# A change to a kernel

A Trainium2 kernel in Tile. Each change is traced through the code before it is run; then its result is given, and at the end why.

## The inputs

From the reference program:

~~~python
D_MODEL = 1024
BATCH = 1
SEQ = 1024
DEPTH = 1
DEC_BATCH = 8
DEC_SEQ = 8
PAST_LEN = 8192
PAGE_SIZE = 128
EPS = 1e-6
POOL_WINDOWS = (2, 4, 8, 16)
N_POOL_GROUPS = len(POOL_WINDOWS)
D_POOL = D_MODEL // 2
POOL_GROUP = D_POOL // N_POOL_GROUPS
POOL_BUF = max(POOL_WINDOWS) - 1
SSM_EXPAND = 2
D_INNER = SSM_EXPAND * D_MODEL
HEAD_DIM = 64
N_HEADS = D_INNER // HEAD_DIM
N_BC_GROUPS = 4
HEADS_PER_GROUP = N_HEADS // N_BC_GROUPS
D_STATE = 128
CONV_W = 4
D_XBC = D_INNER + 2 * N_BC_GROUPS * D_STATE
CHUNK = 128
N_BRANCH = 2
SPLITS = (D_POOL, 2 * D_POOL, 2 * D_POOL + D_INNER, 2 * D_POOL + D_INNER + D_XBC,
          2 * D_POOL + D_INNER + D_XBC + N_HEADS)
IN_COLS = 2 * D_POOL + D_INNER + D_XBC + N_HEADS + N_BRANCH * D_MODEL
kernel_name = "pool_ssd_gated_hybrid_step"
_drawn_inputs = setup_inputs
def setup_inputs(seed: int = 0) -> dict:
    key = jax.random.key(seed)
    ks = jax.random.split(key, 24)
    nrm = lambda k, shape, s: jax.random.normal(k, shape, jnp.float32) * s
    dt0 = jnp.exp(jax.random.uniform(ks[13], (DEPTH, N_HEADS), jnp.float32, np.log(1e-3), np.log(1e-1)))
    return {
        "x_prompt": nrm(ks[0], (BATCH, SEQ, D_MODEL), 1.0),
        "x_sample": nrm(ks[1], (DEC_BATCH, DEC_SEQ, D_MODEL), 1.0),
        "state_pool": nrm(ks[2], (DEPTH, DEC_BATCH, POOL_BUF, D_POOL), 1.0),
        "state_conv": nrm(ks[3], (DEPTH, DEC_BATCH, CONV_W - 1, D_XBC), 1.0),
        "state_ssm": nrm(ks[4], (DEPTH, DEC_BATCH, N_HEADS, HEAD_DIM, D_STATE), 0.5),
        "c_prompt": nrm(ks[5], (BATCH, D_MODEL), 1.0),
        "c_sample": nrm(ks[6], (DEC_BATCH, D_MODEL), 1.0),
        "w_ada": nrm(ks[7], (DEPTH, D_MODEL, 3 * D_MODEL), 0.5 * D_MODEL ** -0.5),
        "b_ada": nrm(ks[8], (DEPTH, 3 * D_MODEL), 0.02),
        "norm_g": 1.0 + nrm(ks[9], (DEPTH, D_MODEL), 0.05),
        "w_in": nrm(ks[10], (DEPTH, D_MODEL, IN_COLS), D_MODEL ** -0.5),
        "conv_w": nrm(ks[11], (DEPTH, CONV_W, D_XBC), CONV_W ** -0.5),
        "conv_b": nrm(ks[12], (DEPTH, D_XBC), 0.02),
        "dt_bias": dt0 + jnp.log(-jnp.expm1(-dt0)),
        "a_log": jnp.log(jax.random.uniform(ks[14], (DEPTH, N_HEADS), jnp.float32, 1.0, 16.0)),
        "d_skip": 1.0 + nrm(ks[15], (DEPTH, N_HEADS), 0.1),
        "ssm_norm_g": 1.0 + nrm(ks[16], (DEPTH, D_INNER), 0.05),
        "pool_w": nrm(ks[17], (DEPTH, N_POOL_GROUPS, POOL_GROUP, POOL_GROUP), POOL_GROUP ** -0.5),
        "pool_scale": 1.0 + nrm(ks[18], (DEPTH, D_POOL), 0.1),
        "w_pool_out": nrm(ks[19], (DEPTH, D_POOL, D_MODEL), D_POOL ** -0.5),
        "w_ssm_out": nrm(ks[20], (DEPTH, D_INNER, D_MODEL), D_INNER ** -0.5),
        "w_o": nrm(ks[21], (DEPTH, D_MODEL, D_MODEL), D_MODEL ** -0.5),
        "final_g": 1.0 + nrm(ks[22], (D_MODEL,), 0.05),
    }
def setup_inputs(seed=0):
    import zlib
    import numpy as np
    out = dict(_drawn_inputs(seed))
    spreads = {}
    factors = {'d_skip': 8.0, 'ssm_norm_g': 7.011, 'pool_scale': 5.987}
    for name, (base, spread) in spreads.items():
        noise = np.random.default_rng([zlib.crc32(name.encode()), seed]).standard_normal(out[name].shape)
        drawn = base * np.exp(spread * noise) if base else spread * noise
        out[name] = __import__('jax').numpy.asarray(drawn.astype(out[name].dtype))
    for name, factor in factors.items():
        out[name] = (out[name] * factor).astype(out[name].dtype)
    return out
~~~

## The kernel

This version passes the check below. Parts that the changes do not touch are left out, as marked.

~~~python
from contextlib import ExitStack
import concourse.bass as bass
import concourse.tile as tile
from concourse import mybir
from concourse.masks import make_identity
from concourse._compat import with_exitstack
F32 = mybir.dt.float32
F32R = mybir.dt.float32r
AF = mybir.ActivationFunctionType
# ... lines 10 to 15 stand in the diff
SEQ = 1024
NB = 8
NS = 64
T = SEQ + NS
DI = 2048
NH = 32
NG = 4
DP = 512
DX = 3072
CH = 128
NC = SEQ // CH
EPS = 1e-6
C_UP, C_ZP, C_Z, C_X, C_DT, C_G = 0, 512, 1024, 3072, 6144, 6176
BLK = ((0, 364), (364, 362), (726, 362))
WINS = (2, 4, 8, 16)
@with_exitstack
def tile_pool_ssd_step(
    ctx: ExitStack, tc: tile.TileContext,
    x_prompt, x_sample, state_pool, state_conv, state_ssm, c_prompt, c_sample,
    w_ada, b_ada, norm_g, w_in, conv_w, conv_b, dt_bias, a_log, d_skip, ssm_norm_g,
    pool_w, pool_scale, w_pool_out, w_ssm_out, w_o, final_g,
    y_prompt, y_sample, new_pool_p, new_conv_p, new_ssm_p, new_pool_s, new_conv_s, new_ssm_s,
):
    nc = tc.nc
    uid = [0]
    def nm(s):
        uid[0] += 1
# ... lines 43 to 49 stand in the diff
    psA = ctx.enter_context(tc.tile_pool(name="psA", bufs=3, space=PSUM))
    psB = ctx.enter_context(tc.tile_pool(name="psB", bufs=5, space=PSUM))
    sp_cm = tc.tile_pool(name="sp", bufs=2)
    sp = sp_cm.__enter__()
    def G(shape, dt=F32):
# ... lines 55 to 60 stand in the diff
        return psA.tile([P, 512], F32, tag="mm", name=nm("mm"))
    def const(shape, name, dt=F32):
# ... lines 63 to 69 stand in the diff
    ident = const([P, P], "ident")
    make_identity(nc, ident)
    mask = sp.tile([P, P], F32, tag="mask", name="mask", bufs=1)
    nc.gpsimd.memset(mask, 1.0)
    nc.gpsimd.affine_select(mask, mask, [[1, P]], ALU.is_ge, 0.0, base=0, channel_multiplier=-1)
    maskS = sp.tile([NS, NB, 8], F32, tag="maskS", name="maskS", bufs=1)
# ... lines 76 to 85 stand in the diff
    nc.gpsimd.memset(eps, EPS)
    rc = const([P, 15], "rc")
    for t in range(15):
        nc.gpsimd.memset(rc[:, t:t + 1], 1.0 / (t + 1))
# ... lines 90 to 126 stand in the diff
    V.tensor_copy(vT, ps[:, :44])
# ... lines 128 to 167 stand in the diff
        V.tensor_tensor(lo, t, hi.bitcast(F32), ALU.subtract)
        hh_.append(hi)
# ... lines 170 to 176 stand in the diff
            lo = wp.tile([P, 4, P], F32R, tag="wlo", name=nm("wlo"))
            act(hi[:, :, :ncols], raw[:, :, :ncols], AF.Copy)
            nc.gpsimd.tensor_tensor(lo[:, :, :ncols], raw[:, :, :ncols], hi[:, :, :ncols].bitcast(F32), ALU.subtract)
            out.append((hi, lo))
        return out
    def gemm(w, rh, rl, nk, done, ncols=P):
        for bi, (o, n) in enumerate(BLK):
            ps = PA()
            for k in range(nk):
                hi, lo = w[k // 4]
                a, b = hi[:, k % 4, :ncols], lo[:, k % 4, :ncols]
# ... lines 188 to 285 stand in the diff
            act(o15[:, 1], ps[:NS, P:2 * P], AF.Copy)
            store_(new_pool_p[0, 0, :, gi * P:(gi + 1) * P], o15[:15, 0])
            store_(new_pool_s[0, :, 7:15, gi * P:(gi + 1) * P], o15[:, 1])
            a = up
            av = us
            for l in range(L):
                st = 1 << l
                o0 = 2 * st - 1
                b = G([P, 15 + SEQ])
                bv = sm.tile([P, NB, 23], F32, tag="bv", name=nm("bv"), bufs=2)
                V.tensor_tensor(b[:, o0:], a[:, o0:15 + SEQ], a[:, o0 - st:15 + SEQ - st], ALU.add)
                V.tensor_tensor(bv[:, :, o0:], av[:, :, o0:], av[:, :, o0 - st:23 - st], ALU.add)
                a, av = b, bv
            wn = WINS[gi]
            d = G([P, T])
            V.scalar_tensor_tensor(d[:, :SEQ], a[:, 15:], 1.0 / wn, up[:, 15:], ALU.mult, ALU.subtract)
            e = sm.tile([P, 15], F32, tag="edge", name=nm("edge"), bufs=1)
            V.tensor_tensor(e[:, :wn - 1], a[:, 15:15 + wn - 1], rc[:, :wn - 1], ALU.mult)
            V.tensor_tensor(d[:, :wn - 1], e[:, :wn - 1], up[:, 15:15 + wn - 1], ALU.subtract)
            V.scalar_tensor_tensor(d[:, SEQ:].rearrange("p (b t) -> p b t", t=8), av[:, :, 15:], 1.0 / wn,
                                   us[:, :, 15:], ALU.mult, ALU.subtract)
            y = G([P, T])
            for o, n in BLK:
                ps = PB()
                mm(ps[:, :n], pwt[:, gi, :], d[:, o:o + n], start=True, stop=True)
                act(y[:, o:o + n], ps[:, :n], AF.Copy, scale=pscl[:, gi:gi + 1])
            yp_[gi] = y
        return run
    def zp_unit(gi):
        def run(w):
# ... lines 316 to 322 stand in the diff
            act(hi, y, AF.Copy)
# ... lines 324 to 347 stand in the diff
            sg = G([P, T])
            def done(o, n, ps):
                act(sg[:, o:o + n], ps[:, :n], AF.Sigmoid)
            proj(w, done)
            store_(gs_d[m], sg)
        return run
    gate_d = dr.tile([NB + 1, D], F32, tag="gate_d", name="gate_d")
    def gate_unit():
        pg = [PB(), PB()]
        for k in range(KT):
            wg = G([P, D])
            load(wg, w_ada[0, k * P:(k + 1) * P, 2 * D:3 * D])
            for half in range(2):
                mm(pg[half][:9, :], scT[:, k, :], wg[:, half * 512:half * 512 + 512], start=(k == 0), stop=(k == KT - 1))
        bg = G([NB + 1, D])
        load(bg, b_ada[0, 2 * D:3 * D].partition_broadcast(NB + 1))
        for half in range(2):
            s = slice(half * 512, half * 512 + 512)
            V.tensor_tensor(bg[:, s], bg[:, s], pg[half][:9, :], ALU.add)
# ... lines 367 to 373 stand in the diff
            load(stc, state_conv[0, :, :, mc * P:(mc + 1) * P].rearrange("b t c -> (b t) c"))
            ps = PB()
            nc.tensor.transpose(ps[:, :24], stc, ident[:24, :24])
            act(rsm[:, :, 0:3], ps[:, :24].rearrange("p (b t) -> p b t", t=3), AF.Copy)
            def done(o, n, ps):
                e = min(o + n, SEQ) - o
                act(rp[:, 3 + o:3 + o + e], ps[:, :e], AF.Copy)
                if e < n:
                    act(rsm[:, :, 3:11], ps[:, e:n].rearrange("p (b t) -> p b t", t=8), AF.Copy)
            proj(w, done)
            t27 = sm.tile([P, 27], F32, tag="t27", name=nm("t27"), bufs=2)
            nc.gpsimd.tensor_copy(t27[:, 0:3], rp[:, SEQ:SEQ + 3])
            nc.gpsimd.tensor_copy(t27[:, 3:27].rearrange("p (b t) -> p b t", t=3), rsm[:, :, 8:11])
            ps = PB()
            nc.tensor.transpose(ps[:27, :P], t27, ident)
            o27 = sm.tile([27, P], F32, tag="o27", name=nm("o27"), bufs=2)
            act(o27, ps[:27, :P], AF.Copy)
            store_(new_conv_p[0, 0, :, mc * P:(mc + 1) * P], o27[0:3])
            store_(new_conv_s[0, :, :, mc * P:(mc + 1) * P], o27[3:27])
            d = G([P, T])
            dv = d[:, SEQ:].rearrange("p (b t) -> p b t", t=8)
            V.tensor_scalar(d[:, :SEQ], rp[:, 0:SEQ], cvT[:, mc:mc + 1], cvT[:, 96 + mc:97 + mc], ALU.mult, ALU.add)
            V.tensor_scalar(dv, rsm[:, :, 0:8], cvT[:, mc:mc + 1], cvT[:, 96 + mc:97 + mc], ALU.mult, ALU.add)
            for k in range(1, 4):
                cw = cvT[:, 24 * k + mc:24 * k + mc + 1]
                V.scalar_tensor_tensor(d[:, :SEQ], rp[:, k:k + SEQ], cw, d[:, :SEQ], ALU.mult, ALU.add)
                V.scalar_tensor_tensor(dv, rsm[:, :, k:k + 8], cw, dv, ALU.mult, ALU.add)
            act(d, d, AF.Silu)
            store(d)
        return run
    xt_ = [None] * 16
# ... lines 405 to 410 left out
    def ssd_chunk(g, c):
# ... lines 412 to 414 left out
        dec = sp.tile([P, 8, P], F32, tag="dec", name=nm("dec"))
        load(dec[:S, :, :S], acs_d[8 * g:8 * g + 8, o:o + S].partition_broadcast(S))
        if c > 0:
            E2 = sp.tile([P, 4, P], F32, tag="E2", name=nm("E2"))
# ... lines 419 to 421 left out
        px = PB()
# ... lines 423 to 425 left out
        xd = sp.tile([P, 8, 64], F32, tag="xd", name=nm("xd"))
        xw = sp.tile([P, 8, 64], F32, tag="xw", name=nm("xw"), bufs=1)
        V.tensor_tensor(xd[:S], pxv, dtT[:S, c, 8 * g:8 * g + 8].unsqueeze(2).to_broadcast([S, 8, 64]), ALU.mult)
        V.tensor_tensor(xw[:S], pxv, wdT[:S, c, 8 * g:8 * g + 8].unsqueeze(2).to_broadcast([S, 8, 64]), ALU.mult)
        pb = PB()
# ... lines 431 to 436 left out
        V.tensor_tensor(cb[:S, :S], pc[:S, :S],
                        mask[:S, :S] if c < NC else maskS.rearrange("p b i -> p (b i)"), ALU.mult)
        for h in range(8):
            V.tensor_scalar(dec[:S, h, :S], dec[:S, h, :S], acT[:S, c, 8 * g + h:8 * g + h + 1], 0.0,
                            ALU.subtract, ALU.min)
        act(dec[:S, :, :S], dec[:S, :, :S], AF.Exp)
        V.tensor_tensor(dec[:S, :, :S], dec[:S, :, :S], cb[:S, :S].unsqueeze(1).to_broadcast([S, 8, S]), ALU.mult)
        pi = PB()
        for h in range(8):
            q, hh = divmod(h, 2)
            mm(pi[64 * hh:64 * hh + 64, q * S:(q + 1) * S], xd[:S, h, :], dec[:S, h, :S], start=True, stop=True)
        if c == NC:
            pn = PB()
            Bb = sp.tile([P, 8, P], F32, tag="dec", name=nm("Bb"))[:NS]
# ... lines 451 to 456 stand in the diff
                for q in range(4):
                    nc.tensor.transpose(pt[:, q * P:(q + 1) * P], h0[:, q, :], ident)
                hT = sp.tile([P, 512], F32, tag="hT", name=nm("hT"), bufs=1)
                act(hT, pt, AF.Copy)
                for q in range(4):
                    mm(pn[:, q * S + 8 * b:q * S + 8 * b + 8], hT[:, q * P:(q + 1) * P],
                       Cf[:, o + 8 * b:o + 8 * b + 8], start=True, stop=True)
                pu = PB()
                for q in range(4):
                    mm(pu[:, q * P:(q + 1) * P], xw[:S, 2 * q:2 * q + 2, :], Bb[:, b, :], start=True, stop=True)
                for q in range(4):
                    V.scalar_tensor_tensor(h0[:, q, :], h0[:, q, :], E2[:, q, 8 * b + 7:8 * b + 8],
                                           pu[:, q * P:(q + 1) * P], ALU.mult, ALU.add)
                store_(new_ssm_s[0, b, 8 * g:8 * g + 8].rearrange("(q h) p n -> (h p) q n", h=2), h0)
# ... lines 471 to 474 left out
        if c > 0:
            t = sp.tile([P, 4, P], F32, tag="yt", name=nm("yt"), bufs=1)
            V.tensor_tensor(t[:, :, :S], pn[:, :4 * S].rearrange("p (q i) -> p q i", i=S), E2[:, :, :S], ALU.mult)
            V.tensor_tensor(t[:, :, :S], pi[:, :4 * S].rearrange("p (q i) -> p q i", i=S), t[:, :, :S], ALU.add)
            ysrc = [t[:, q, :S] for q in range(4)]
        else:
            ysrc = [pi[:, q * S:(q + 1) * S] for q in range(4)]
        for q in range(4):
            xm = xt_[4 * g + q][:, o:o + S]
            V.scalar_tensor_tensor(xm, xm, Dv[:, 4 * g + q:4 * g + q + 1], ysrc[q], ALU.mult, ALU.add)
        if c < NC:
            pu = PB()
            mm(pu, bt, xw.rearrange("p h d -> p (h d)"), start=True, stop=True)
            hn = sp.tile([P, 512], F32, tag="hst", name=nm("hst"))
            if c == 0:
# ... lines 490 to 496 stand in the diff
                pt = PB()
                for q in range(4):
                    nc.tensor.transpose(pt[:, q * P:(q + 1) * P], hn[:, q * P:(q + 1) * P], ident)
                fo = sp.tile([P, 4, P], F32, tag="h0", name=nm("fo"), bufs=2)
                act(fo, pt.rearrange("p (q n) -> p q n", n=P), AF.Copy)
                store_(new_ssm_p[0, 0, 8 * g:8 * g + 8].rearrange("(q h) p n -> (h p) q n", h=2), fo)
    SPILL = (0, 1)
    mpool = []
    def M(shape=(P, T), dt=F32):
        return mpool[0].tile(list(shape), dt, tag="m", name=nm("m"))
    y_d = {m: dr.tile([P, T], F32, tag=f"y{m}", name=f"y{m}") for g in SPILL for m in range(4 * g, 4 * g + 4)}
    def spill(g):
        if g in SPILL:
            for m in range(4 * g, 4 * g + 4):
# ... lines 511 to 537 stand in the diff
        return (wcols(C_Z + m * P), z_unit(m))
    def group(g):
        o = []
        for q in range(4):
            mc = 4 * g + q
            o.append((wcols(C_X + mc * P), conv_unit(mc, put(xt_, mc))))
        o.append((wcols(C_X + (16 + g) * P), conv_unit(16 + g, put(Bt_, g))))
        o.append((wcols(C_X + (20 + g) * P), conv_unit(20 + g, put(Ct_, g))))
        return o
# ... lines 547 to 553 stand in the diff
        out, j = [], 0
        for i, u in enumerate(main):
            out.append(u)
            e = (i + 1) * len(side) // len(main)
            out += side[j:e]
            j = e
# ... lines 560 to 580 stand in the diff
    nxt = 0
    done_w = 0
    for i, (pf, run) in enumerate(units):
        if pf is not None:
            while nxt < len(widx) and nxt <= done_w + AHEAD:
                pend[widx[nxt]] = units[widx[nxt]][0]()
                nxt += 1
            done_w += 1
            run(pend.pop(i))
        else:
            run(None)
    rstd = sq_acc
    for o, n in BLK:
        ps = PB()
# ... lines 595 to 630 stand in the diff
            load(raw, w_o[0, k * P:(k + 1) * P, c])
            act(hi[:, c], raw, AF.Copy)
            V.tensor_tensor(lo[:, c], raw, hi[:, c].bitcast(F32), ALU.subtract)
# ... lines 634 to 640 stand in the diff
        ml.append(lo)
    fg = M((P, D))
    load(fg, final_g.partition_broadcast(P))
    gp_ = M((P, D))
    load(gp_, gate_d[0:1, :].squeeze(0).partition_broadcast(P))
    gsm = M((P, D))
    for b in range(NB):
        load(gsm[8 * b:8 * b + 8, :], gate_d[b + 1:b + 2, :].squeeze(0).partition_broadcast(8))
    sso = const([P, 9], "sso")
    for i in range(9):
        n = P if i < 8 else NS
        xt = M((P, D))
        load(xt[:n], x_prompt[0, i * P:(i + 1) * P, :] if i < 8 else x_sample.rearrange("b t d -> (b t) d"))
        gt = gp_ if i < 8 else gsm
        r = M((P, D))
        for half in range(2):
# ... lines 657 to 676 left out
def kernel(**inputs):
    import numpy as _np
    import concourse.bacc as _bacc
    from concourse.bass_utils import run_bass_kernel_spmd as _run
    nc = _bacc.Bacc("TRN2", target_bir_lowering=False, num_devices=1)
    arrays, args = {}, []
    for name in _INS:
        a = _np.ascontiguousarray(inputs[name])
        arrays[f"in_{name}"] = a
        args.append(nc.dram_tensor(f"in_{name}", a.shape, mybir.dt.from_np(a.dtype), kind="ExternalInput").ap())
# ... lines 687 to 693 stand in the diff
~~~

## The check

Each version is built for the chip and then run in the instruction-level simulator with its race detector on. The run must end, and the outputs must be finite and agree with the reference within bounds. A version can fail by a data race, a semaphore race, a deadlock, NaN or inf, wrong values, a read of memory that it has not written, or a refusal by the build. The simulator fills memory that was never written with NaN and refuses most reads of bytes that still belong to an earlier tile. Tile gives a tile its slot at its first write; tiles of one tag take their slots in the order in which the code first writes them, while other ready work may be reordered; a deadlock over slots is found when the kernel is built.

## Change 1, to the kernel above

~~~diff
--- before.py
+++ after.py
@@ -10,6 +10,8 @@
 ALU = mybir.AluOpType
 PSUM = bass.MemoryType.PSUM
 DRAM = bass.MemoryType.DRAM
+PRI = 0
+TCKW = dict(schedule_with_timeline_sim=True)
 P = 128
 D = 1024
 KT = D // P
@@ -43,7 +45,7 @@
         return f"{s}_{uid[0]}"
     cp = ctx.enter_context(tc.tile_pool(name="cp", bufs=1))
     hp = ctx.enter_context(tc.tile_pool(name="hp", bufs=16))
-    gp = ctx.enter_context(tc.tile_pool(name="gp", bufs=14))
+    gp = ctx.enter_context(tc.tile_pool(name="gp", bufs=13))
     wp = ctx.enter_context(tc.tile_pool(name="wp", bufs=3))
     sm = ctx.enter_context(tc.tile_pool(name="sm", bufs=2))
     dr = ctx.enter_context(tc.tile_pool(name="dr", bufs=1, space=DRAM))
@@ -55,6 +57,8 @@
         return gp.tile(shape, dt, tag="G", name=nm("G"))
     def H(shape, dt=F32R):
         return hp.tile(shape, dt, tag="H", name=nm("H"))
+    def R(shape=(P, T), dt=F32):
+        return sp.tile(list(shape), dt, tag="rp", name=nm("rp"), bufs=3)
     def PB():
         return psB.tile([P, 512], F32, tag="ps", name=nm("ps"))
     def PA():
@@ -63,7 +67,6 @@
         return cp.tile(shape, dt, tag=name, name=name)
     load = nc.sync.dma_start
     store_ = nc.scalar.dma_start
-    ctx.enter_context(tc.manual_schedule(engines={mybir.EngineType.SP}))
     mm = nc.tensor.matmul
     act = nc.scalar.activation
     V = nc.vector
@@ -76,10 +79,12 @@
     nc.gpsimd.memset(maskS, 1.0)
     nc.gpsimd.affine_select(maskS, maskS, [[8, NB], [1, 8]], ALU.is_ge, 0.0, base=0, channel_multiplier=-1)
     nc.gpsimd.affine_select(maskS, maskS, [[-8, NB], [0, 8]], ALU.is_ge, 0.0, base=0, channel_multiplier=1)
+    blkS = sp.tile([NS, NS], F32, tag="blkS", name="blkS", bufs=1)
     blk = const([NS, NB], "blk")
     nc.gpsimd.memset(blk, 1.0)
     nc.gpsimd.affine_select(blk, blk, [[-8, NB]], ALU.is_ge, 0.0, base=0, channel_multiplier=1)
     nc.gpsimd.affine_select(blk, blk, [[8, NB]], ALU.is_ge, 0.0, base=7, channel_multiplier=-1)
+    nc.gpsimd.tensor_copy(blkS.rearrange("p (b i) -> p b i", i=8), blk.unsqueeze(2).to_broadcast([NS, NB, 8]))
     ones = const([P, P], "ones")
     nc.gpsimd.memset(ones, 1.0)
     eps = const([P, 1], "eps")
@@ -90,37 +95,25 @@
     c9 = G([NB + 1, D])
     load(c9[0:1, :], c_prompt)
     load(c9[1:NB + 1, :], c_sample)
-    act(c9, c9, AF.Silu)
     xr = []
     for i in range(9):
         n = P if i < 8 else NS
-        xt = G([P, D])
+        xt = H([P, D], F32)
         load(xt[:n], x_prompt[0, i * P:(i + 1) * P, :] if i < 8 else x_sample.rearrange("b t d -> (b t) d"))
         xr.append((xt, n))
-    va = sp.tile([120, P], F32, tag="va", name="va", bufs=2)
-    load(va[0:96, :], conv_w[0].rearrange("k (m p) -> (k m) p", p=P))
-    load(va[96:120, :], conv_b[0].rearrange("(m p) -> m p", p=P))
-    vb = sp.tile([44, P], F32, tag="va", name="vb", bufs=2)
-    load(vb[0:16, :], b_ada[0, 0:2048].rearrange("(m p) -> m p", p=P))
-    load(vb[16:24, :], norm_g[0].rearrange("(m p) -> m p", p=P))
-    load(vb[24:40, :], ssm_norm_g[0].rearrange("(m p) -> m p", p=P))
-    load(vb[40:44, :], pool_scale[0].rearrange("(m p) -> m p", p=P))
-    dtb = const([NH, 2], "dtb")
-    load(dtb[:, 0:1], dt_bias[0].rearrange("(h o) -> h o", o=1))
-    load(dtb[:, 1:2], a_log[0].rearrange("(h o) -> h o", o=1))
-    Dv = const([P, 16], "Dv")
-    for hh in range(2):
-        load(Dv[64 * hh:64 * hh + 64, :], d_skip[0].rearrange("(m h) -> h m", h=2)[hh].partition_broadcast(64),
-             allow_slow_non_contiguous=True)
+        if i == 1:
+            va = sp.tile([120, P], F32, tag="va", name="va", bufs=2)
+            vb = sp.tile([44, P], F32, tag="va", name="vb", bufs=2)
+            store_(vb[0:16, :], b_ada[0, 0:2048].rearrange("(m p) -> m p", p=P))
+            store_(vb[16:24, :], norm_g[0].rearrange("(m p) -> m p", p=P))
+            store_(vb[24:40, :], ssm_norm_g[0].rearrange("(m p) -> m p", p=P))
+            store_(vb[40:44, :], pool_scale[0].rearrange("(m p) -> m p", p=P))
+    act(c9, c9, AF.Silu)
     scT = const([P, KT, NB + 1], "scT")
     ps = PB()
     for k in range(KT):
         nc.tensor.transpose(ps[:, k * 9:k * 9 + 9], c9[:, k * P:(k + 1) * P], ident[:9, :9])
     V.tensor_copy(scT, ps[:, :72].rearrange("p (k b) -> p k b", b=9))
-    cvT = sp.tile([P, 120], F32, tag="cvT", name="cvT", bufs=1)
-    ps = PB()
-    nc.tensor.transpose(ps[:, :120], va, ident[:120, :120])
-    V.tensor_copy(cvT, ps[:, :120])
     vT = const([P, 44], "vT")
     ps = PB()
     nc.tensor.transpose(ps[:, :44], vb, ident[:44, :44])
@@ -128,40 +121,47 @@
     bs1 = const([P, KT], "bs1")
     V.tensor_scalar(bs1, vT[:, 8:16], 1.0, None, ALU.add)
     gn = vT[:, 16:24]
-    gss = vT[:, 24:40]
+    gss_ = vT[:, 24:40]
     pscl = vT[:, 40:44]
+    def ada_load(k):
+        o = []
+        for half in range(2):
+            wa = sp.tile([P, KT, P], F32, tag="dec", name=nm("ada")) if half else R([P, KT, P])
+            load(wa, w_ada[0, :, half * D + k * P: half * D + (k + 1) * P].rearrange("(k p) c -> p k c", p=P))
+            o.append(wa)
+        return o
     ss = const([P, 9], "ss")
-    V.memset(ss, 1.0)
+    rs = const([P, 9], "rs")
+    xT = [G([P, T]) for k in range(KT)]
     sqj = G([P, D])
     for i, (xt, n) in enumerate(xr):
         act(sqj[:n], xt[:n], AF.Square, accum_out=ss[:n, i:i + 1])
-    rs = const([P, 9], "rs")
-    act(rs, ss, AF.Sqrt, bias=eps, scale=1.0 / D)
-    V.reciprocal(rs, rs)
-    for i, (xt, n) in enumerate(xr):
+        act(rs[:n, i:i + 1], ss[:n, i:i + 1], AF.Sqrt, bias=eps[:n], scale=1.0 / D)
+        V.reciprocal(rs[:n, i:i + 1], rs[:n, i:i + 1])
         V.tensor_scalar(xt[:n], xt[:n], rs[:n, i:i + 1], None, ALU.mult)
+        for h in range(2):
+            px = PB()
+            for j in range(4):
+                k = 4 * h + j
+                nc.tensor.transpose(px[:, j * P:j * P + n], xt[:n, k * P:(k + 1) * P], ident[:n, :n])
+            for j in range(4):
+                if j % 2:
+                    V.tensor_copy(xT[4 * h + j][:, i * P:i * P + n], px[:, j * P:j * P + n])
+                else:
+                    act(xT[4 * h + j][:, i * P:i * P + n], px[:, j * P:j * P + n], AF.Copy)
     hh_, hl_ = [], []
-    for k in range(KT):
+    def h_unit(k, wa):
         pm = PB()
         for half in range(2):
-            wa = G([P, KT, P])
-            load(wa, w_ada[0, :, half * D + k * P: half * D + (k + 1) * P].rearrange("(k p) c -> p k c", p=P))
             for kk in range(KT):
-                mm(pm[:, half * 9:half * 9 + 9], wa[:, kk, :], scT[:, kk, :], start=(kk == 0), stop=(kk == KT - 1))
+                mm(pm[:, half * 9:half * 9 + 9], wa[half][:, kk, :], scT[:, kk, :], start=(kk == 0), stop=(kk == KT - 1))
         md = sm.tile([P, 2, 9], F32, tag="md", name=nm("md"))
         V.tensor_scalar(md[:, 0, :], pm[:, 0:9], vT[:, k:k + 1], None, ALU.add)
         V.tensor_scalar(md[:, 1, :], pm[:, 9:18], bs1[:, k:k + 1], gn[:, k:k + 1], ALU.add, ALU.mult)
-        t = G([P, T])
-        for half in range(2):
-            px = PB()
-            for j in range(4):
-                nc.tensor.transpose(px[:, j * P:(j + 1) * P], xr[half * 4 + j][0][:, k * P:(k + 1) * P], ident)
-            V.tensor_scalar(t[:, half * 512:half * 512 + 512], px, md[:, 1, 0:1], md[:, 0, 0:1], ALU.mult, ALU.add)
-        px = PB()
-        nc.tensor.transpose(px[:, :NS], xr[8][0][:NS, k * P:(k + 1) * P], ident[:NS, :NS])
+        t = xT[k]
+        V.tensor_scalar(t[:, :SEQ], t[:, :SEQ], md[:, 1, 0:1], md[:, 0, 0:1], ALU.mult, ALU.add)
         ts_ = t[:, SEQ:].rearrange("p (b i) -> p b i", i=8)
-        V.tensor_tensor(ts_, px[:, :NS].rearrange("p (b i) -> p b i", i=8),
-                        md[:, 1, 1:9].unsqueeze(2).to_broadcast([P, NB, 8]), ALU.mult)
+        V.tensor_tensor(ts_, ts_, md[:, 1, 1:9].unsqueeze(2).to_broadcast([P, NB, 8]), ALU.mult)
         V.tensor_tensor(ts_, ts_, md[:, 0, 1:9].unsqueeze(2).to_broadcast([P, NB, 8]), ALU.add)
         hi, lo = H([P, T]), H([P, T])
         act(hi, t, AF.Copy)
@@ -170,7 +170,8 @@
         hl_.append(lo)
     def prep(src, nk, ncols=P):
         out = []
-        for k0 in range(0, nk, 4):
+        with tc.high_priority(PRI):
+          for k0 in range(0, nk, 4):
             raw = wp.tile([P, 4, P], F32, tag="raw", name=nm("raw"))
             load(raw[:, :, :ncols], src[k0 * P:(k0 + 4) * P, :].rearrange("(k p) c -> p k c", p=P))
             hi = wp.tile([P, 4, P], F32R, tag="whi", name=nm("whi"))
@@ -188,98 +189,136 @@
                 mm(ps[:ncols, :n], a, rh[k][:, o:o + n], start=(k == 0), stop=False)
                 mm(ps[:ncols, :n], a, rl[k][:, o:o + n], start=False, stop=False)
                 mm(ps[:ncols, :n], b, rh[k][:, o:o + n], start=False, stop=(k == nk - 1))
-            done(o, n, ps)
+            with tc.high_priority(PRI):
+                done(o, n, ps)
     def proj(w, done, ncols=P):
         gemm(w, hh_, hl_, KT, done, ncols)
+    def first_proj(ws, dones):
+        pss = [[PA() for _ in BLK], [PB() for _ in BLK]]
+        wa = [ada_load(0), ada_load(1)]
+        for k in range(KT):
+            h_unit(k, wa.pop(0))
+            if k + 2 < KT:
+                wa.append(ada_load(k + 2))
+            for w, pb in zip(ws, pss):
+                hi, lo = w[k // 4]
+                a, b = hi[:, k % 4, :], lo[:, k % 4, :]
+                for (o, n), ps in zip(BLK, pb):
+                    mm(ps[:, :n], a, hh_[k][:, o:o + n], start=(k == 0), stop=False)
+                    mm(ps[:, :n], a, hl_[k][:, o:o + n], start=False, stop=False)
+                    mm(ps[:, :n], b, hh_[k][:, o:o + n], start=False, stop=(k == KT - 1))
+        for done, pb in zip(dones, pss):
+            for (o, n), ps in zip(BLK, pb):
+                done(o, n, ps)
     def wcols(c0, n=P):
         return lambda: prep(w_in[0, :, c0:c0 + n], KT, n)
+    def late_loads():
+        load(va[0:96, :], conv_w[0].rearrange("k (m p) -> (k m) p", p=P))
+        load(va[96:120, :], conv_b[0].rearrange("(m p) -> m p", p=P))
+        load(dtb[:, 0:1], dt_bias[0].rearrange("(h o) -> h o", o=1))
+        for hh in range(2):
+            load(Dv[64 * hh:64 * hh + 64, :], d_skip[0].rearrange("(m h) -> h m", h=2)[hh].partition_broadcast(64),
+                 allow_slow_non_contiguous=True)
+        ps = PB()
+        nc.tensor.transpose(ps[:, :120], va, ident[:120, :120])
+        V.tensor_copy(cvT, ps[:, :120])
+    dtb = const([NH, 2], "dtb")
+    Dv = const([P, 16], "Dv")
+    cvT = sp.tile([P, 120], F32, tag="cvT", name="cvT", bufs=1)
     acs_d = dr.tile([NH, T], F32, tag="acs_d", name="acs_d")
     E_d = dr.tile([NH, T], F32, tag="E_d", name="E_d")
-    el_d = dr.tile([NH, NC], F32, tag="el_d", name="el_d")
     dtT = sp.tile([P, 9, NH], F32, tag="dtT", name="dtT", bufs=1)
     acT = sp.tile([P, 9, NH], F32, tag="acT", name="acT", bufs=1)
     wdT = sp.tile([P, 9, NH], F32, tag="wdT", name="wdT", bufs=1)
-    Elb = sp.tile([P, NH, NC], F32, tag="Elb", name="Elb", bufs=1)
+    Elb = sp.tile([P, NC, NH], F32, tag="Elb", name="Elb", bufs=1)
     def dt_unit(w):
         s = G([NH, T])
         def done(o, n, ps):
             act(s[:, o:o + n], ps[:NH, :n], AF.Identity, bias=dtb[:, 0:1])
         proj(w, done, NH)
-        r = G([NH, T])
-        V.tensor_scalar(r, s, 0.0, None, ALU.max)
-        act(s, s, AF.Abs)
-        act(s, s, AF.Exp, scale=-1.0)
-        q = G([NH, T])
-        V.tensor_scalar(q, s, 2.0, None, ALU.add)
+        F = 9 * NH
+        ps = PB()
+        V.memset(ps[NS:, 8 * NH:F], 0.0)
+        for c in range(9):
+            n = P if c < 8 else NS
+            nc.tensor.transpose(ps[:n, c * NH:(c + 1) * NH], s[:, c * P:c * P + n], ident[:NH, :NH])
+        def tmp(tag, bufs):
+            return sp.tile([P, 512], F32, tag=tag, name=nm(tag), bufs=bufs)[:, :F]
+        x = tmp("xd", 2)
+        V.tensor_copy(x, ps[:, :F])
+        r, e, q, s2, p = tmp("xd", 2), tmp("xw", 1), tmp("h0", 2), tmp("h0", 2), tmp("hT", 1)
+        V.tensor_scalar(r, x, 0.0, None, ALU.max)
+        act(e, x, AF.Abs)
+        act(e, e, AF.Exp, scale=-1.0)
+        V.tensor_scalar(q, e, 2.0, None, ALU.add)
         V.reciprocal(q, q)
-        V.tensor_tensor(s, s, q, ALU.mult)
-        s2 = q
-        V.tensor_tensor(s2, s, s, ALU.mult)
-        p = G([NH, T])
+        V.tensor_tensor(e, e, q, ALU.mult)
+        V.tensor_tensor(s2, e, e, ALU.mult)
         V.tensor_scalar(p, s2, 1.0 / 17, None, ALU.mult)
         for kk in (15, 13, 11, 9, 7, 5, 3):
             V.scalar_tensor_tensor(p, p, 1.0 / kk, s2, ALU.add, ALU.mult)
-        V.scalar_tensor_tensor(p, p, 1.0, s, ALU.add, ALU.mult)
-        dt = r
+        V.scalar_tensor_tensor(p, p, 1.0, e, ALU.add, ALU.mult)
+        dt = dtT.rearrange("p c h -> p (c h)")
         V.scalar_tensor_tensor(dt, p, 2.0, r, ALU.mult, ALU.add)
-        An = dtb[:, 1:2]
-        act(An, An, AF.Exp)
-        V.tensor_scalar(An, An, -1.0, None, ALU.mult)
-        a = s
-        V.tensor_scalar(a, dt, An, None, ALU.mult)
-        rm = q
-        V.memset(rm, 1.0)
-        V.memset(rm[:, 0:SEQ].rearrange("p (c j) -> p c j", j=CH)[:, :, 0:1], 0.0)
-        V.memset(rm[:, SEQ:].rearrange("p (c j) -> p c j", j=8)[:, :, 0:1], 0.0)
-        ac = p
-        V.tensor_tensor_scan(ac, rm, a, 0.0, ALU.mult, ALU.add)
-        store_(acs_d, ac)
-        E = a
-        act(E, ac, AF.Exp)
+        A = sp.tile([P, NH], F32, tag="A", name="A", bufs=1)
+        load(A, a_log[0].partition_broadcast(P))
+        act(A, A, AF.Exp)
+        a = q
+        V.scalar_tensor_tensor(a.rearrange("p (c h) -> p c h", h=NH), dtT, -1.0,
+                               A.unsqueeze(1).to_broadcast([P, 9, NH]), ALU.mult, ALU.mult)
+        pa = PB()
+        mm(pa[:, :256], mask, a[:, :256], start=True, stop=True)
+        mm(pa[:NS, 256:F], maskS.rearrange("p b i -> p (b i)"), a[:NS, 256:F], start=True, stop=True)
+        pt = PB()
+        mm(pt[:, :256], ones, a[:, :256], start=True, stop=True)
+        mm(pt[:NS, 256:F], blkS, a[:NS, 256:F], start=True, stop=True)
+        ac = acT.rearrange("p c h -> p (c h)")
+        wd = wdT.rearrange("p c h -> p (c h)")
+        for n, f in ((P, slice(0, 256)), (NS, slice(256, F))):
+            V.tensor_copy(ac[:n, f], pa[:n, f])
+            V.tensor_tensor(wd[:n, f], pt[:n, f], ac[:n, f], ALU.subtract)
+            act(wd[:n, f], wd[:n, f], AF.Exp)
+            V.tensor_tensor(wd[:n, f], wd[:n, f], dt[:n, f], ALU.mult)
+        act(Elb.rearrange("p c h -> p (c h)"), pt[:, :256], AF.Exp)
+        at = s
+        for c0 in range(0, 9, 4):
+            cs = range(c0, min(c0 + 4, 9))
+            n = sum(P if c < 8 else NS for c in cs)
+            ps = PB()
+            for c in cs:
+                m = P if c < 8 else NS
+                nc.tensor.transpose(ps[:NH, (c - c0) * P:(c - c0) * P + m], acT[:m, c, :], ident[:m, :m])
+            V.tensor_copy(at[:, c0 * P:c0 * P + n], ps[:NH, :n])
+        store_(acs_d, at)
+        E = G([NH, T])
+        act(E, at, AF.Exp)
         store_(E_d, E)
-        el = const([NH, NC], "el")
-        V.tensor_copy(el, E[:, 0:SEQ].rearrange("p (c j) -> p c j", j=CH)[:, :, CH - 1])
-        store_(el_d, el)
-        load(Elb, el_d.partition_broadcast(P))
-        wd = q
-        for o, n, j in ((0, SEQ, CH), (SEQ, NS, 8)):
-            av = ac[:, o:o + n].rearrange("p (c j) -> p c j", j=j)
-            V.tensor_tensor(wd[:, o:o + n].rearrange("p (c j) -> p c j", j=j),
-                            av[:, :, j - 1:j].to_broadcast([NH, n // j, j]), av, ALU.subtract)
-        act(wd, wd, AF.Exp)
-        V.tensor_tensor(wd, wd, dt, ALU.mult)
-        for src, dst in ((dt, dtT), (ac, acT), (wd, wdT)):
-            ps = PB()
-            for c in range(9):
-                n = P if c < 8 else NS
-                nc.tensor.transpose(ps[:n, c * NH:(c + 1) * NH], src[:, c * P:c * P + n], ident[:NH, :NH])
-            V.tensor_copy(dst[:, 0:8, :], ps[:, :256].rearrange("p (c h) -> p c h", h=NH))
-            V.tensor_copy(dst[:NS, 8, :], ps[:NS, 256:288])
-    sp_in = G([120, DP])
-    load(sp_in, state_pool[0].rearrange("b t c -> (b t) c"))
-    load(new_pool_s[0, :, 0:7, :], state_pool[0, :, 8:15, :])
-    pwt = G([P, 4, P])
-    load(pwt, pool_w[0].rearrange("g c d -> c g d"))
+    pwt = sp.tile([P, 4, P], F32, tag="E2", name="pwt")
+    def pool_loads():
+        load(pwt, pool_w[0].rearrange("g c d -> c g d"))
+        load(new_pool_s[0, :, 0:7, :], state_pool[0, :, 8:15, :])
     ph_, pl_, yp_ = [None] * 4, [None] * 4, [None] * 4
-    def u_unit(gi):
+    def u_unit(gi, pj=None):
         def run(w):
             L = gi + 1
             up = G([P, 15 + SEQ])
             us = sm.tile([P, NB, 23], F32, tag="us", name=nm("us"), bufs=1)
-            V.memset(up[:, 0:15], 0.0)
-            ps = PB()
-            nc.tensor.transpose(ps[:, :120], sp_in[:, gi * P:(gi + 1) * P], ident[:120, :120])
-            act(us[:, :, 0:15], ps[:, :120].rearrange("p (b t) -> p b t", t=15), AF.Copy)
+            stp = sm.tile([120, P], F32, tag="stc", name=nm("stp"), bufs=2)
+            load(stp, state_pool[0, :, :, gi * P:(gi + 1) * P].rearrange("b t c -> (b t) c"))
             def done(o, n, ps):
                 e = min(o + n, SEQ) - o
                 act(up[:, 15 + o:15 + o + e], ps[:, :e], AF.Copy)
                 if e < n:
                     act(us[:, :, 15:23], ps[:, e:n].rearrange("p (b t) -> p b t", t=8), AF.Copy)
-            proj(w, done)
+            yield done
+            V.memset(up[:, 0:15], 0.0)
+            ps = PB()
+            nc.tensor.transpose(ps[:, :120], stp, ident[:120, :120])
+            V.tensor_copy(us[:, :, 0:15], ps[:, :120].rearrange("p (b t) -> p b t", t=15))
+            u64 = sm.tile([P, NB, 8], F32, tag="u64", name=nm("u64"), bufs=1)
+            nc.gpsimd.tensor_copy(u64, us[:, :, 15:23])
             ps = PB()
             nc.tensor.transpose(ps[:15, :P], up[:, SEQ:SEQ + 15], ident)
-            u64 = sm.tile([P, NB, 8], F32, tag="u64", name=nm("u64"), bufs=1)
-            nc.gpsimd.tensor_copy(u64, us[:, :, 15:23])
             nc.tensor.transpose(ps[:NS, P:2 * P], u64.rearrange("p b t -> p (b t)"), ident)
             o15 = sm.tile([NS, 2, P], F32, tag="o15", name=nm("o15"), bufs=1)
             act(o15[:15, 0], ps[:15, :P], AF.Copy)
@@ -316,7 +355,7 @@
             sz = G([P, T])
             def done(o, n, ps):
                 act(sz[:, o:o + n], ps[:, :n], AF.Silu)
-            proj(w, done)
+            yield done
             y = yp_[gi]
             V.tensor_tensor(y, y, sz, ALU.mult)
             hi, lo = G([P, T], F32R), G([P, T], F32R)
@@ -324,24 +363,42 @@
             V.tensor_tensor(lo, y, hi.bitcast(F32), ALU.subtract)
             ph_[gi], pl_[gi] = hi, lo
         return run
+    def projected(f):
+        def run(w):
+            it = f(w)
+            done = next(it)
+            proj(w, done)
+            for _ in it:
+                pass
+        return run
+    def first_unit(w):
+        ws = w
+        its = [u_unit(0)(None), zp_unit(0)(None)]
+        first_proj(ws, [next(it) for it in its])
+        for it in its:
+            for _ in it:
+                pass
     gs_d = [dr.tile([P, T], F32, tag=f"gs{m}", name=f"gs{m}") for m in range(8)]
     m1_d = [dr.tile([P, T], F32, tag=f"m1{m}", name=f"m1{m}") for m in range(8)]
-    gsig = [None] * 8
+    P_d = [dr.tile([P, T], F32, tag=f"P{m}", name=f"P{m}") for m in range(8)]
+    def P_unit(m):
+        def run(w):
+            pt = G([P, T])
+            def done(o, n, ps):
+                V.tensor_copy(pt[:, o:o + n], ps[:, :n])
+            gemm(w, ph_, pl_, 4, done)
+            store_(P_d[m], pt)
+        return run
     def gpool_unit(m):
         def run(w):
+            pt = R()
+            load(pt, P_d[m])
             sg = G([P, T])
             def done(o, n, ps):
                 act(sg[:, o:o + n], ps[:, :n], AF.Sigmoid)
+                nc.gpsimd.tensor_tensor(pt[:, o:o + n], pt[:, o:o + n], sg[:, o:o + n], ALU.mult)
             proj(w, done)
-            gsig[m] = sg
-        return run
-    def P_unit(m):
-        def run(w):
-            sg = gsig[m]
-            def done(o, n, ps):
-                V.tensor_tensor(sg[:, o:o + n], sg[:, o:o + n], ps[:, :n], ALU.mult)
-            gemm(w, ph_, pl_, 4, done)
-            store_(m1_d[m], sg)
+            store_(m1_d[m], pt)
         return run
     def gssm_unit(m):
         def run(w):
@@ -367,7 +424,7 @@
         store_(gate_d, bg)
     def conv_unit(mc, store):
         def run(w):
-            rp = sp.tile([P, 3 + SEQ], F32, tag="rp", name=nm("rp"))
+            rp = R([P, 3 + SEQ])
             rsm = sm.tile([P, NB, 11], F32, tag="rsm", name=nm("rsm"), bufs=2)
             V.memset(rp[:, 0:3], 0.0)
             stc = sm.tile([24, P], F32, tag="stc", name=nm("stc"), bufs=2)
@@ -451,6 +508,8 @@
             V.tensor_tensor(Bb, bt[:S].unsqueeze(1).to_broadcast([NS, NB, P]),
                             blk.unsqueeze(2).to_broadcast([NS, NB, P]), ALU.mult)
             for b in range(NB):
+                if b % 2 == 0:
+                    yield
                 h0 = sp.tile([P, 4, P], F32, tag="h0", name=nm("h0"), bufs=2)
                 load(h0, state_ssm[0, b, 8 * g:8 * g + 8].rearrange("(q h) p n -> (h p) q n", h=2))
                 pt = PB()
@@ -490,7 +549,7 @@
                 act(hn, pu, AF.Copy)
             else:
                 V.tensor_tensor(hn.rearrange("p (h d) -> p h d", d=64), hst[g].rearrange("p (h d) -> p h d", d=64),
-                                Elb[:, 8 * g:8 * g + 8, c:c + 1].to_broadcast([P, 8, 64]), ALU.mult)
+                                Elb[:, c, 8 * g:8 * g + 8].unsqueeze(2).to_broadcast([P, 8, 64]), ALU.mult)
                 V.tensor_tensor(hn, hn, pu, ALU.add)
             hst[g] = hn
             if c == NC - 1:
@@ -511,27 +570,30 @@
                 store_(y_d[m], xt_[m])
                 xt_[m] = None
     sq_acc = cp.tile([P, T], F32, tag="sqacc", name="sqacc")
+    v_d = {m: dr.tile([P, T], F32, tag=f"v{m}", name=f"v{m}") for m in y_d}
     def z_unit(m):
         def run(w):
             y = xt_[m]
             if y is None:
-                y = M()
+                y = R()
                 load(y, y_d[m])
-                xt_[m] = y
             sz = G([P, T])
             def done(o, n, ps):
                 act(sz[:, o:o + n], ps[:, :n], AF.Silu)
             proj(w, done)
             V.tensor_tensor(y, y, sz, ALU.mult)
-            if m == 8:
+            if m == 0:
                 act(sq_acc, y, AF.Square)
             else:
                 act(sz, y, AF.Square)
                 nc.gpsimd.tensor_tensor(sq_acc, sq_acc, sz, ALU.add)
+            if m in v_d:
+                store_(v_d[m], y)
         return run
-    def gpair(m):
-        return [(wcols(C_G + m * P), gpool_unit(m)),
-                (lambda: prep(w_pool_out[0, :, m * P:(m + 1) * P], 4), P_unit(m))]
+    def Pu(m):
+        return (lambda: prep(w_pool_out[0, :, m * P:(m + 1) * P], 4), P_unit(m))
+    def gpo(m):
+        return (wcols(C_G + m * P), gpool_unit(m))
     def gss(m):
         return (wcols(C_G + D + m * P), gssm_unit(m))
     def zt(m):
@@ -547,7 +609,10 @@
     def plain(f):
         return (None, lambda w: f())
     def ssd_list(g):
-        l = [plain(lambda c=c: ssd_chunk(g, c)) for c in (0, 1, 2, 3, 8, 4, 5, 6, 7)]
+        l = []
+        for c in (0, 1, 2, 3, 8, 4, 5, 6, 7):
+            it = ssd_chunk(g, c)
+            l += [plain(lambda it=it: next(it, None))] * (5 if c == NC else 1)
         l.append(plain(lambda: spill(g)))
         return l
     def weave(main, side):
@@ -560,21 +625,25 @@
         return out
     def close_sp():
         sp_cm.__exit__(None, None, None)
-        mpool.append(ctx.enter_context(tc.tile_pool(name="mp", bufs=11)))
-    units = [(wcols(C_DT, NH), dt_unit)]
-    for gi in range(4):
-        units.append((wcols(C_UP + gi * P), u_unit(gi)))
-        units.append((wcols(C_ZP + gi * P), zp_unit(gi)))
-    for m in range(8):
-        units += gpair(m)
+        mpool.append(ctx.enter_context(tc.tile_pool(name="mp", bufs=12)))
+    units = [(lambda: [wcols(C_UP)(), wcols(C_ZP)()], first_unit)]
+    units.append(plain(pool_loads))
+    for gi in range(1, 4):
+        units.append((wcols(C_UP + gi * P), projected(u_unit(gi))))
+        units.append((wcols(C_ZP + gi * P), projected(zp_unit(gi))))
+        if gi == 1:
+            units.append(plain(late_loads))
+    units.append((wcols(C_DT, NH), dt_unit))
+    units += [Pu(m) for m in range(8)]
     units += group(0)
     units.append(plain(gate_unit))
-    units += weave([gss(m) for m in range(4)] + group(1), ssd_list(0))
-    units += weave([gss(m) for m in range(4, 8)] + group(2), ssd_list(1))
-    units += weave(group(3), ssd_list(2))
-    units += weave([zt(m) for m in range(8, 12)], ssd_list(3))
+    gt = [gpo(m) for m in range(8)] + [gss(m) for m in range(8)]
+    units += weave(gt[0:5] + group(1), ssd_list(0))
+    units += weave(gt[5:10] + group(2), ssd_list(1))
+    units += weave(gt[10:16] + group(3), ssd_list(2))
+    units += weave([zt(m) for m in range(12)], ssd_list(3))
     units.append(plain(close_sp))
-    units += [zt(m) for m in range(12, 16)] + [zt(m) for m in range(8)]
+    units += [zt(m) for m in range(12, 16)]
     AHEAD = 1
     pend = {}
     widx = [i for i, u in enumerate(units) if u[0] is not None]
@@ -595,36 +664,39 @@
         mm(ps[:, :n], ones, sq_acc[:, o:o + n], start=True, stop=True)
         act(rstd[:, o:o + n], ps[:, :n], AF.Sqrt, bias=eps, scale=1.0 / DI)
     V.reciprocal(rstd, rstd)
-    yh, yl = [], []
-    for m in range(16):
-        hi, lo = H([P, T]), (M(dt=F32R) if m in (6, 7, 8) else G([P, T], F32R))
+    yh, yl = [None] * 16, [None] * 16
+    KO = list(range(8, 16)) + list(range(8))
+    for m in KO:
+        if m in v_d:
+            xt_[m] = M()
+            load(xt_[m], v_d[m])
+        hi, lo = H([P, T]), (M(dt=F32R) if m in (5, 6, 7) else G([P, T], F32R))
         act(hi, xt_[m], AF.Copy, scale=vT[:, 24 + m:25 + m])
         V.scalar_tensor_tensor(lo, xt_[m], vT[:, 24 + m:25 + m], hi.bitcast(F32), ALU.mult, ALU.subtract)
-        yh.append(hi)
-        yl.append(lo)
+        yh[m], yl[m] = hi, lo
     ms = []
     for m in range(8):
         w = prep(w_ssm_out[0, :, m * P:(m + 1) * P], 16)
-        r = G([P, T])
+        r = M()
         load(r, gs_d[m])
         nc.gpsimd.tensor_tensor(r, r, rstd, ALU.mult)
-        mt = M() if m < 7 else G([P, T])
+        mt = M()
         load(mt, m1_d[m])
         pss = [PA() for _ in BLK]
-        for k in range(16):
+        for k in KO:
             hi, lo = w[k // 4]
             a, b = hi[:, k % 4, :], lo[:, k % 4, :]
             for bi, (o, n) in enumerate(BLK):
-                mm(pss[bi][:, :n], a, yh[k][:, o:o + n], start=(k == 0), stop=False)
+                mm(pss[bi][:, :n], a, yh[k][:, o:o + n], start=(k == KO[0]), stop=False)
                 mm(pss[bi][:, :n], a, yl[k][:, o:o + n], start=False, stop=False)
-                mm(pss[bi][:, :n], b, yh[k][:, o:o + n], start=False, stop=(k == 15))
+                mm(pss[bi][:, :n], b, yh[k][:, o:o + n], start=False, stop=(k == KO[-1]))
         for bi, (o, n) in enumerate(BLK):
             V.tensor_tensor(r[:, o:o + n], pss[bi][:, :n], r[:, o:o + n], ALU.mult)
             V.tensor_tensor(mt[:, o:o + n], mt[:, o:o + n], r[:, o:o + n], ALU.add)
         ms.append(mt)
     wo = []
     for k in range(8):
-        hi, lo = H([P, D]), (G([P, D], F32R) if k < 6 else M((P, D), F32R))
+        hi, lo = H([P, D]), (G([P, D], F32R) if k < 5 else M((P, D), F32R))
         for half in range(2):
             c = slice(half * 512, half * 512 + 512)
             raw = wp.tile([P, 512], F32, tag="raw", name=nm("raw"))
@@ -634,7 +706,7 @@
         wo.append((hi, lo))
     mh, ml = [], []
     for k in range(8):
-        hi, lo = H([P, T]), (G([P, T], F32R) if k < 7 else M(dt=F32R))
+        hi, lo = H([P, T]), G([P, T], F32R)
         act(hi, ms[k], AF.Copy)
         V.tensor_tensor(lo, ms[k], hi.bitcast(F32), ALU.subtract)
         mh.append(hi)
@@ -687,7 +759,7 @@
     for i, (shape, dtype) in enumerate(_OUTS):
         dt = mybir.dt.from_np(_np.dtype(dtype))
         args.append(nc.dram_tensor(f"out_{i}", shape, dt, kind="ExternalOutput").ap())
-    with tile.TileContext(nc) as tc:
+    with tile.TileContext(nc, **TCKW) as tc:
         tile_pool_ssd_step(tc, *args)
     r = _run(nc, [arrays], core_ids=[0])
     return tuple(r.results[0][f"out_{i}"] for i in range(len(_OUTS)))
~~~

### Trace

1. Hunks in order.
   - Header: `PRI`, `TCKW`. Pool `gp` goes from 14 to 13 slots. New `R()`, tag `rp`, bufs=3. The SP `manual_schedule` goes.
   - Masks: new `blkS` [64,64], copied by GpSimd from `blk`.
   - Setup loads: `xt` moves to tag H. `vb` loads on the ACT queue. `va`, `dtb`, `Dv`, `cvT` are filled in `late_loads`.
   - Norm and transpose: per-tile `ss`/`rs`, and eight `xT` G tiles. `h_unit` takes `ada_load` tiles (tags `rp` and `dec`).
   - `prep`, and `done` in `gemm`, run under `high_priority(PRI)`. New `first_proj` uses three PA and three PB banks.
   - `dt_unit`: softplus in the transposed layout, with cumulative sums by matmul. `Elb` becomes [P,NC,NH].
   - Pool: `pwt` moves to tag `E2` and is loaded in `pool_loads`. `u_unit` and `zp_unit` become generators. New `P_d`.
   - `ssd_chunk` yields inside the `b` loop. New `v_d`. `z_unit` uses `R()`.
   - Unit list rewritten. `mp` goes from 11 to 12. The tail runs in `KO` order.

2. Masks and setup. `blk` gets its memset and two selects before `tensor_copy(blkS...)`, all in SBUF. `ss[:n, i:i+1]` is written by `accum_out` before `act(rs[:n...])` reads exactly those rows, so the missing `V.memset(ss, 1.0)` leaves no unwritten read. The four `vb` loads cover rows 0 to 43 (16+8+16+4=44), and the transpose reads 44.

3. H and G slots at the start. Nine `xt` tiles take H, leaving 7 of 16. `hi, lo` pairs 0 to 2 fit, and pair 3 needs an `xt` slot, whose last readers are the transposes issued before any `h_unit`. G holds `c9`, `sqj` and 8 `xT`, which is 10 of 13. Both close.

4. `first_proj`. `ada_load(0)` and `(1)` take two `rp` and two `dec` slots; `ada_load(2)` follows `h_unit(0)`. `rp` has 3 slots and `dec` has 2, and each older tile's readers come earlier. PSUM: 3 PA, 3 PB held and one `pm`, so 4 of 5 PB. Weights: two `prep` calls make four `whi` tiles in 3 slots. The fourth (zp, k 4..7) waits for up's k 0..3 tile, whose readers are the matmuls at k=0..3. The zp tile is needed only at k=4. No cycle.

5. Who writes `pwt` before its first read? The old code had `load(pwt, pool_w[0]...)` directly after the allocation, ahead of all units. The new code has `pwt = sp.tile([P, 4, P], F32, tag="E2", name="pwt")`, and the load stands only inside `def pool_loads()`. The unit list begins
   `units = [(lambda: [wcols(C_UP)(), wcols(C_ZP)()], first_unit)]`
   `units.append(plain(pool_loads))`.
   The run loop visits i=0 first. `pf` is not None, so it calls `units[0][0]()` and, with AHEAD=1, the prep of the next weighted unit. Index 1 has `pf` None and is not in `widx`. Then `run(pend.pop(0))` calls `first_unit`.

6. Does `first_unit` reach the `pwt` read, or stop at the yield? `its = [u_unit(0)(None), zp_unit(0)(None)]`; `next(it)` stops at `yield done`. After `first_proj`, the loop `for it in its: for _ in it: pass` runs both generators to their end. The remainder of `u_unit(0)` builds `a`, `d`, and then for each of the three `BLK` entries issues
   `mm(ps[:, :n], pwt[:, gi, :], d[:, o:o + n], start=True, stop=True)`
   with gi=0. It reads `pwt[:, 0, :]`, 128 partitions by 512 bytes. Nothing has written that tile under that name: `pool_loads` is unit 1 and has not been traced. No other write to `pwt` is printed, and the elided unit and SSD lines belong to code that runs later. Dependencies follow program order, so the later load becomes a write after this read, never its producer. Reordering cannot repair that. The three matmuls at gi=0 consume a tile with no write; gi=1..3 come after the load and are sound.

7. What do they find? `pwt` has no earlier write from which to take a slot or data. If an address is given, the bytes are either unwritten (NaN fill) or another tile's. The result would flow into `y`, `yp_[0]`, `ph_[0]` and every `P_unit`, but the read itself is met first.

8. `dt_unit`. `V.memset(ps[NS:, 8 * NH:F], 0.0)` fills rows 64..127 of columns 256..287, and the last transpose fills rows 0..63. The copy of all 288 columns reads written data. `tmp` tags: `xd` two, `xw` one, `h0` two, `hT` one, all within their bufs. `mask[j,i]`=1 for i>=j gives an inclusive sum down partitions, and `maskS` does it per block of 8; `blkS` gives the total of each block of 8. Two `start=True` matmuls in one bank use disjoint columns, and the second clears bits, not data, as the Trainium skill's PSUM page says; nothing accumulates afterwards. Rows 64 up of chunk 8 in `acT` and `wdT` stay unwritten, but the transpose takes `acT[:m, c, :]` with m=64 and the chunk reads `[:S]`. `Elb[:, c, 8g:8g+8]` matches its new layout.

9. Generator count. The yields fall at b=0, 2, 4, 6, so five `next` calls finish chunk 8; `ssd_list` repeats five times. Each lambda binds its own `it`. Across a yield `pi` and `pn` hold two PB, with `pt` and `pu` that makes 4 of 5.

10. G in the weaves. During `weave(gt[0:5] + group(1), ssd_list(0))` the six tiles of group 0 and up to six of group 1 make 12 of 13. In the last weave 4+6 stay held, plus `sz`. Closes.

11. Tail. lo tiles: G takes 8..15 and 0..4, which is 13; M takes three. At m=7, M holds 3 lo, 7 `mt`, `r` and `mt`, which is 12 of 12. `KO` starts with `w[2]`, then `w[3]`, while `w[0]` and `w[1]` are still unread. Is `w[3]` stuck with 3 slots? Slots come from a free pool; `w[2]` is released after k=8..11, so `w[3]` gets that slot. This closes as long as allocation is not strict rotation. wo lo 5 plus mh lo 8 gives 13 G.

12. Other late loads. `late_loads` runs after gi=1 and before `dt_unit` and `group(0)`, the first readers of `dtb`, `cvT` and `Dv`. Only `pwt` is placed after a reader.

13. Weighing. The `pwt` read in `first_unit` is certain on every schedule, since program order itself puts the read ahead of the only write. In the run it comes before any risk in the tail; a deadlock over slots there would be found earlier, when the kernel is built. The forecast is a read of memory never written. A lesser chance is that the builder reports it as a refusal, or as a wait for a slot that the read itself blocks.

Verdict before the run: it reads memory that it has not written, or goes out of bounds (chance of passing: 4 in 100).

### Result

The version read memory that it had not written, or went out of bounds.

~~~text
RuntimeError: Attempt to read data for sbuf tensor pwt_382 (id: 47) accessed memory that's uninitialized
~~~

## Trying a fix

Steps 5 and 6 found this fault: `pwt_382` is the tile named `pwt`, read by `first_unit` with gi=0 while its only load stands in unit 1. The load has to precede that read; calling `pool_loads` after `first_proj` supplies this and still keeps it behind the first weights.

~~~diff
--- before.py
+++ after.py
@@ -376,4 +376,5 @@
         its = [u_unit(0)(None), zp_unit(0)(None)]
         first_proj(ws, [next(it) for it in its])
+        pool_loads()
         for it in its:
             for _ in it:
@@ -628,5 +629,4 @@
         mpool.append(ctx.enter_context(tc.tile_pool(name="mp", bufs=12)))
     units = [(lambda: [wcols(C_UP)(), wcols(C_ZP)()], first_unit)]
-    units.append(plain(pool_loads))
     for gi in range(1, 4):
         units.append((wcols(C_UP + gi * P), projected(u_unit(gi))))
~~~

The load of all four `pwt` groups is now traced before the three gi=0 matmuls, so they depend on it, and it runs once. Tag `E2` has two slots and no earlier printed user, so no new slot wait arises. The copy into `new_pool_s` covers rows 0 to 6, apart from the stores to rows 7 to 14. The main risk is a fault later in the rewritten softplus, the weaves or the tail that this read hid; the printed counts there close. Chance of passing: 84 in 100.

The patched version passed the check.

The passing run confirms that tracing `load(pwt, ...)` before the gi=0 matmuls was the missing order; the patched version was not run on a chip. The patch cures the fault and adds no order beyond the load that the read needs. It gives up only the separate unit; `pool_loads` stays deferred, and the `new_pool_s` copy moves with it. Swapping the first two units would also trace the load before the read.

## Why change 1 failed

Program order fixes who produces the bytes: a load traced after a reader can only be ordered after that read, never made its source. Before the change, the load stood next to the allocation of `pwt`, ahead of every unit. A chip would be harmed as well (not run): the gi=0 matmuls would multiply by whatever the SBUF slot held.

The trace in hindsight. The forecast was right. Steps 5 and 6 decided it. One detail is false: step 12 counts `dt_unit` and `group(0)` as the first readers of `Dv` too, but the printed code first reads `Dv` in `ssd_chunk`, which is later still, so its conclusion stands. Recounted: 7 free H slots, 4 of 5 PB, five `next` calls, 12 of 12 M tiles at m=7, and 13 G tiles for both sets of lo tiles all hold. Step 7 left open whether `pwt` would get an address; the message settles that the build finished and the simulator met unwritten bytes. Step 11's condition about slot rotation is answered by the same fact: a deadlock over slots is found when the kernel is built, and this version was built with those tail lines. Step 13's lesser chance of a refusal or slot wait did not occur. The patched version passed, so the check met no second fault behind this one.

To carry over. When a load is moved from straight-line setup into a deferred unit, find its place in the unit list and check that it is traced before the first reader, following any generator past its yield to the end of its body.
